# A change to a kernel

A Trainium2 kernel in raw Bass. Each change is traced through the code before it is run; then its result is given, and at the end why.

## The inputs

From the reference program:

~~~python
D_MODEL = 2048
BATCH = 1
SEQ = 512
DEPTH = 1
DEC_BATCH = 8
DEC_SEQ = 1
PAST_LEN = 2048
PAGE_SIZE = 128
N_HEADS = 16
N_KV_HEADS = 2
HEAD_DIM = 64
GROUP = N_HEADS // N_KV_HEADS
ATTN_WIDTH = N_HEADS * HEAD_DIM
KV_WIDTH = N_KV_HEADS * HEAD_DIM
WINDOW = 128
BLOCK = WINDOW
ROPE_THETA = 10000.0
CONV_WIDTH = D_MODEL // 2
CONV_K = 3
D_FF = 5632
PLE_DIM = 256
RMS_EPS = 1e-6
IN_COLS = ATTN_WIDTH + 2 * KV_WIDTH + 3 * CONV_WIDTH + 2 * D_MODEL
kernel_name = "hybrid_swa_sink_shortconv_convffn_step"
_drawn_inputs = setup_inputs
def setup_inputs(seed: int = 0) -> dict:
    key = jax.random.key(seed)
    ks = jax.random.split(key, 26)
    f32 = jnp.float32
    def nrm(k, shape, scale=1.0):
        return jax.random.normal(k, shape, f32) * scale
    def gain(k):
        return 1.0 + 0.05 * jax.random.normal(k, (DEPTH, D_MODEL), f32)
    return {
        "x_prompt": nrm(ks[0], (BATCH, SEQ, D_MODEL)),
        "x_sample": nrm(ks[1], (DEC_BATCH, DEC_SEQ, D_MODEL)),
        "state_attn_k": nrm(ks[2], (DEPTH, DEC_BATCH, WINDOW, N_KV_HEADS, HEAD_DIM)),
        "state_attn_v": nrm(ks[3], (DEPTH, DEC_BATCH, WINDOW, N_KV_HEADS, HEAD_DIM)),
        "state_conv": nrm(ks[4], (DEPTH, DEC_BATCH, CONV_K - 1, CONV_WIDTH)),
        "state_ffn_conv": nrm(ks[5], (DEPTH, DEC_BATCH, CONV_K - 1, D_FF)),
        "p_prompt": nrm(ks[6], (DEPTH, BATCH, SEQ, PLE_DIM)),
        "p_sample": nrm(ks[7], (DEPTH, DEC_BATCH, DEC_SEQ, PLE_DIM)),
        "norm_mix_pre": gain(ks[8]),
        "norm_mix_post": gain(ks[9]),
        "norm_ffn_pre": gain(ks[10]),
        "norm_ffn_post": gain(ks[11]),
        "w_in": nrm(ks[12], (DEPTH, D_MODEL, IN_COLS), D_MODEL ** -0.5),
        "attn_sinks": nrm(ks[13], (DEPTH, N_HEADS), 0.5),
        "conv_w": nrm(ks[14], (DEPTH, CONV_K, CONV_WIDTH), CONV_K ** -0.5),
        "w_attn_branch": nrm(ks[15], (DEPTH, ATTN_WIDTH, D_MODEL), ATTN_WIDTH ** -0.5),
        "w_conv_branch": nrm(ks[16], (DEPTH, CONV_WIDTH, D_MODEL), CONV_WIDTH ** -0.5),
        "b_gate": nrm(ks[17], (DEPTH, 2, D_MODEL), 0.02),
        "w_o": nrm(ks[18], (DEPTH, D_MODEL, D_MODEL), D_MODEL ** -0.5),
        "w_ffn_up": nrm(ks[19], (DEPTH, D_MODEL, 2 * D_FF), D_MODEL ** -0.5),
        "ffn_conv_w": nrm(ks[20], (DEPTH, CONV_K, D_FF), CONV_K ** -0.5),
        "ffn_conv_b": nrm(ks[21], (DEPTH, D_FF), 0.02),
        "w_ffn_down": nrm(ks[22], (DEPTH, D_FF, D_MODEL), D_FF ** -0.5),
        "w_ple": nrm(ks[23], (DEPTH, PLE_DIM, D_MODEL), PLE_DIM ** -0.5),
        "w_ple_gate": nrm(ks[24], (DEPTH, D_MODEL, D_MODEL), D_MODEL ** -0.5),
    }
def setup_inputs(seed=0):
    import zlib
    import numpy as np
    out = dict(_drawn_inputs(seed))
    spreads = {}
    factors = {'attn_sinks': 8.0, 'b_gate': 8.0, 'ffn_conv_b': 5.062}
    for name, (base, spread) in spreads.items():
        noise = np.random.default_rng([zlib.crc32(name.encode()), seed]).standard_normal(out[name].shape)
        drawn = base * np.exp(spread * noise) if base else spread * noise
        out[name] = __import__('jax').numpy.asarray(drawn.astype(out[name].dtype))
    for name, factor in factors.items():
        out[name] = (out[name] * factor).astype(out[name].dtype)
    return out
~~~

## The kernel

This version passes the check below. Parts that the changes do not touch are left out, as marked.

~~~python
from contextlib import ExitStack
import concourse.bass as bass
from concourse import mybir
import numpy as np
P = 128
D = 2048
KD = D // P
TP, TS = 512, 8
T = TP + TS
HALF = T // 2
HD, NH, NKV, GRP = 64, 16, 2, 8
KA = NH * HD // P
FF = 5632
KF = FF // P
PLE = 256
KP = PLE // P
BLK = 128
NB = TP // BLK
EPS = 1e-6
SCALE = HD ** -0.5
KH = 8
U_Q, U_CONV, U_SIG = 2, 6, 18
U_BR = 32
U_AT = U_BR + KD // 2
U_O = U_AT + KD // 2
U_UP = U_O + KD // 2
U_DOWN = U_UP + KF
DOWN_NK = (8, 8, 6)
U_GATE = U_DOWN + 8 * 3
U_END = U_GATE + KD // 2
SETS = ((0, U_BR, 8), (U_O, 8, 8), (U_UP, KF, 8),
        (U_DOWN, 8, 8), (U_DOWN + 8, 8, 8), (U_DOWN + 16, 8, 6), (U_GATE, 8, 8))
NBR = 2 * KD
PLAIN = (0, U_UP, U_GATE)
CONV_H = 14 * U_BR + 7 * (U_AT - U_BR)
BR_H = 14 * U_BR + 7 * (U_O - U_BR)
PLE_H = BR_H + 14 * (U_UP - U_O)
NPH = 8
R_CONV = U_BR + 1
R_O = R_CONV + KD // 2
R_PLE = R_O + KD // 2
NR = R_PLE + 1 + U_END - U_UP
def kind(u):
    return "g" if u < U_Q or u >= U_SIG else "q" if u < U_CONV else "CuB"[(u - U_CONV) % 3]
def gate_of(u):
    return u if u < U_Q else u - U_SIG + U_Q
ATT = {U_CONV + 7: 0, U_CONV + 10: 1, **{U_SIG + n: n + 2 for n in range(14)}}
# ... lines 48 to 53 stand in the diff
def gates_of(u):
    m = 2 * (u - U_BR)
    first = [m - 1] if u > U_BR and u != U_AT else []
    late = [LATE_GATES[u]] if u in LATE_GATES else []
    return first + late + ([m] if u not in (U_AT - 1, U_O) else [])
GATES = [m for u in range(U_BR, U_O + 1) for m in gates_of(u)]
GATE_AT = {m: p for p, m in enumerate(GATES)}
TURN = {u + 1: n for u, n in ATT.items() if u != LAST}
STORING = [u for u in range(U_BR) if kind(u) in "qgB"]
def stores_before(u):
    return sum(w < u and w % 2 == u % 2 for w in STORING)
def h_of(u, j, h=0):
    if u < U_BR:
        return 14 * u + 2 * j + h
    if u < U_O:
        return 14 * U_BR + 7 * (u - U_BR) + j
    return BR_H + 14 * (u - U_O) + 2 * j + h + (NPH if u >= U_UP else 0)
def r_of(u):
    if u < U_BR:
        return u + 1
    if u < U_O:
        return R_CONV + (u - U_BR) // 2
    return R_O + u - U_O + (1 if u >= U_UP else 0)
def unit_of(r):
    if r < R_CONV:
        return r - 1
    if r < R_O:
        return U_BR + 2 * (r - R_CONV) + 1
    return U_O + r - R_O - (1 if r > R_PLE else 0)
C_MIXPRE, C_MIXPOST, C_FFNPRE, C_FFNPOST = 0, KD, 2 * KD, 3 * KD
C_CONVW = 4 * KD
C_BGATE = C_CONVW + 3 * KA
C_FCONVW = C_BGATE + 2 * KD
C_FCONVB = C_FCONVW + 3 * KF
NCHAN = C_FCONVB + KF
def build(nc, sstream, x_in, p_in, chan_in, sinkp_in, sinks_in, cstate_in, fstate_in,
# ... lines 90 to 93 left out
    with ExitStack() as ctx:
# ... lines 95 to 100 left out
        def at(name, shape, offset, dt=f32):
# ... lines 102 to 110 left out
        def sub(name, shape, dt=f32):
            t_ = at(name, shape, o[0], dt)
            o[0] += -(-int(np.prod(shape[1:])) // 8) * 32
# ... lines 114 to 146 left out
        kT_sb = sub("kT_sb", [P, BLK + T])
        v_tok = sub("v_tok", [P, NB + 1, P])
# ... lines 149 to 167 left out
        SR = 3 * 32 + GRP
        k_cache = sub("k_cache", [P, TS, BLK])
        v_cache = sub("v_cache", [P, TS, P])
        ss_sb = sub("ss_sb", [SR, TS // 2, BLK])
# ... lines 172 to 178 left out
        q_blk = [sub(f"q_blk{i}", [P, 2, BLK]) for i in range(2)]
        before = sub("before", [P, BLK])
        half_of = sub("half_of", [P, 2, BLK])
        s_sb = sub("s_sb", [P, 4, BLK])
        pT_sb = sub("pT_sb", [P, 2, 4, BLK])
        aw = sub("aw", [P, 2, T])
# ... lines 185 to 225 left out
        SPAN = 87
# ... lines 227 to 247 left out
        pair = [ctx.enter_context(nc.psum_tensor(f"pair{i}", [P, 2, 512], f32)) for i in range(4)]
        bank = [pair[2][:, 0, :], pair[2][:, 1, :], pair[3][:, 0, :], pair[3][:, 1, :]]
        def keys_of(g, j):
            return bank[g].rearrange("p (v j s) -> p v j s", v=2, j=2)[:, :, j, :]
# ... lines 252 to 255 left out
        def both(i):
            return pair[i][:, :, 0:HALF]
# ... lines 258 to 273 left out
        def earlier(u, s=None):
# ... lines 275 to 309 left out
        PLE_S = len(SPLIT)
# ... lines 311 to 355 left out
        def halves(s, h):
            kh = SETS[s][2] // 2
            return slice(h * kh, (h + 1) * kh)
# ... lines 359 to 373 left out
        def sem(name):
            return ctx.enter_context(nc.semaphore(name))
# ... lines 376 to 396 left out
        pool_set = sem("pool_set")
# ... lines 398 to 403 left out
        v_stored = sem("v_stored")
# ... lines 405 to 427 left out
        a_rdy = sem("a_rdy")
# ... lines 429 to 491 left out
        def rows_merged(eng, rows):
            eng.wait_ge(merged_ready, rows)
        block = ctx.enter_context(nc.Block())
        @block.sync
        def _(sp):
# ... lines 497 to 513 left out
            def kv_piece(q, a, b, done):
                c = slice(a % KH * P, (a % KH + b - a) * P)
# ... lines 516 to 591 left out
            sp.wait_ge(a_rdy, 16)
# ... lines 593 to 753 left out
        def _(pe):
            def quarter_of(k):
                return s_raw[0][k // KH], s_raw[0][2 + k // KH], slice(k % KH * P, (k % KH + 1) * P)
            def x_half(k, h):
                return raw4[:, 2 * (k // KH) + h, k % KH, :]
            def square_sum():
                pe.wait_ge(sq_added, KD - 1)
                for h in range(2):
                    mm = pe.matmul(pair[1][:, h, 0:HALF], ones[:, :],
                                   sqacc1[:, h * HALF:(h + 1) * HALF], start=True, stop=True)
                mm.then_inc(sum_ready, 1)
            pe.wait_ge(pool_set, 1)
            for n in range(9):
                pe.matmul(pair[0][:, 0, 0:P], ones[:, :], ones[:, :], start=True, stop=True)
            for k in range(KD):
# ... lines 769 to 771 left out
                for n, w in enumerate(quarter_of(k)[:2]):
# ... lines 773 to 776 left out
                    for h in range(2):
                        mm = pe.matmul(pair[2 + n][:, h, 0:HALF], w[:, quarter_of(k)[2]], x_half(k, h),
                                       start=k == 0, stop=k == KD - 1, skip_group_check=True)
                mm.then_inc(kv_used, 1)
            def v_turn():
                pe.wait_ge(scaled, 4)
                for b in range(NB):
                    pe.transpose(bank[2][:, b * P:(b + 1) * P], vT_sb[:, b * P:(b + 1) * P],
                                 ident[:, :])
                pe.transpose(bank[3][0:TS, 0:P], vT_sb[:, TP:T], ident[:, :]).then_inc(v_turned, 1)
            def sample_scores():
                pe.wait_ge(qs_rdy, KA)
                pe.wait_ge(k_placed, 1)
                pe.wait_ge(kc_in, 48)
                for g in range(NKV):
                    for n in range(TS):
                        r = 32 * (2 * g + n % 2)
                        mm = pe.matmul(bank[2 * g][r:r + GRP, (n // 2) * P:(n // 2 + 1) * P],
                                       q_s[HD * g:HD * g + HD, :, n],
                                       k_cache[HD * g:HD * g + HD, n, :], start=True, stop=True)
                    mm.then_inc(sample_pe, 1)
            def sample_turn():
                pe.wait_ge(sample_dve, 3)
                for n in range(TS // 2):
                    mm = pe.transpose(bank[1][:, n * SR:(n + 1) * SR], ss_sb[:, n, :],
                                      ident[0:SR, 0:SR])
                mm.then_inc(sample_pe, 1)
            def sample_values():
                pe.wait_ge(sample_dve, 4)
                for g in range(NKV):
                    for n in range(TS):
                        r = 32 * (2 * g + n % 2)
                        mm = pe.matmul(bank[0][HD * g:HD * g + HD, n * TS:(n + 1) * TS],
                                       v_cache[:, n, HD * g:HD * g + HD], pTs_sb[:, n // 2, r:r + GRP],
                                       start=True, stop=True)
                mm.then_inc(sample_pe, 1)
            def scores(n):
                blk, w = step_of(n)
                pe.wait_ge(q_in[n % 2], 16 * (n // 2 + 1))
                if n == 0:
# ... lines 817 to 832 stand in the diff
            def values(n):
                blk = step_of(n)[0]
# ... lines 835 to 846 stand in the diff
                    return {0: v_turn}
                if u == U_CONV + 3:
                    return {0: sample_scores}
                if u == U_CONV + 4:
                    return {0: sample_turn, 3: sample_values}
                here = {}
                if u in TURN or u in ATT:
                    here[-1] = lambda: (scores(ATT[u]) if u in ATT else None,
                                        values(TURN[u]) if u in TURN else None)
                if u in ATT:
                    here[4] = lambda: turn(ATT[u])
                if u == LAST:
                    here[5] = lambda: values(ATT[u])
                return here
            banks = [(0, 0), (0, 1), (1, 0), (1, 1)]
            def bank_of(j, parity):
                a, b = banks[(parity, 3, parity, 2, parity, 3, parity)[j]]
                return pair[a][:, b, 0:HALF]
            def banks_free(s, u, j, parity):
                copies = 1 - earlier(u, s)
                if j == 0 and not (isinstance(u, int) and u < 2):
                    pe.wait_ge(c21_out, u - 1)
                if j == 1 and not (isinstance(u, int) and u == 0):
                    pe.wait_ge(c12_out, u)
                if j == 2:
                    pe.wait_ge(r1_out, u + copies)
                if j == 3 and not (isinstance(u, int) and u == 0):
                    pe.wait_ge(c11_out, u)
                if j == 4:
                    pe.wait_ge(r2_out, u + copies)
                if j == 5:
                    pe.wait_ge(r5_out, u + copies)
                if j == 6:
                    pe.wait_ge(c22_out, u + 1)
                if isinstance(u, int) and u - 1 in PLAIN and j == 3:
# ... lines 882 to 884 left out
            def x_sum(n):
# ... lines 886 to 888 left out
                for h in range(2):
                    mm = pe.matmul(pair[2][:, h, 0:HALF], ones[:, :],
                                   sq_x[n % 7][:, h * HALF:(h + 1) * HALF],
                                   start=n == 0, stop=False, skip_group_check=True)
                mm.then_inc(xsq_summed, 1)
            def rest_of_sum():
                pe.wait_ge(sq_added, KD - 1 + KD - 7)
                for h in range(2):
                    mm = pe.matmul(pair[2][:, h, 0:HALF], ones[:, :],
                                   sq_sum[:, h * HALF:(h + 1) * HALF],
                                   start=False, stop=True, skip_group_check=True)
                mm.then_inc(sum_ready, 1)
            def plain_unit(s, also={}):
# ... lines 902 to 911 left out
                for k in range(nk * 2):
# ... lines 913 to 921 left out
                    for row, n, h in blocks(k):
# ... lines 923 to 927 left out
                        mm = pe.matmul(pair[a][:, b, 0:HALF],
                                       s_raw[r % 2][2 * n + k // KH][:, row % KH * P:(row % KH + 1) * P], src,
                                       start=row == 0, stop=row == nk * 2 - 1, skip_group_check=True)
                    if k >= 2:
                        mm.then_inc(v_used, 1)
                    if k in also:
                        also[k]()
            def split_plain_unit():
                pe.wait_ge(root_rdy, 1)
                for k in range(KD):
# ... lines 938 to 946 left out
                    for (wt, r), (n, h, b) in order:
                        mm = pe.matmul(pair[h][:, b, 0:HALF],
# ... lines 949 to 951 left out
                                       stop=k == KD - 1 and r is x_lo, skip_group_check=True)
                        if k == KD - 1 and r is x_lo and (n, h) == (0, 0):
                            mm.then_inc(v_used, 1)
                    if k >= 3:
                        mm.then_inc(v_used, 1)
            def raw_product(s, u, j, parity):
# ... lines 958 to 963 left out
                for h in range(2):
# ... lines 965 to 981 left out
                    for kk in range(kh):
# ... lines 983 to 985 left out
                        mm = pe.matmul(out, w[:, kk * P:kk * P + P], src[:, k, :],
                                       start=j in (0, 1, 3) and k == 0, stop=k == nk - 1,
                                       skip_group_check=True)
                    mm.then_inc(v_used, 1)
# ... lines 990 to 1002 left out
            def split_product(s, u, j, parity, weights):
# ... lines 1004 to 1008 left out
                for h in range(2):
# ... lines 1010 to 1012 left out
                    for kk in range(kh):
                        k = h * kh + kk
                        for n, (wt, r) in enumerate(((v_hi, hi), (v_hi, lo), (v_lo, hi))):
                            mm = pe.matmul(out, wt[:, slot, kk * P:kk * P + P], r[:, k, :],
                                           start=j in (0, 1, 3) and k == 0 and n == 0,
                                           stop=k == nk - 1 and n == 2,
                                           skip_group_check=True)
                    mm.then_inc(v_used, 1)
# ... lines 1021 to 1038 left out
            def half_sums(phase):
                pe.wait_ge(sq_h_added, added_squares(phase, 31))
                pe.matmul(pair[2][:, 1, 0:HALF], ones[:, :], sq_acc[:, 1, :],
                          start=True, stop=True).then_inc(half_rdy, 1)
                pe.matmul(pair[2][:, 0, 0:HALF], ones[:, :], sq_acc[:, 0, :],
                          start=True, stop=False)
            def last_square(phase):
                pe.wait_ge(sq_h_rdy, 32 * phase + 32)
                pe.matmul(pair[2][:, 0, 0:HALF], ones[:, :], sq_h[:, 1, :],
                          start=False, stop=True).then_inc(half_rdy, 1)
            def token_sums(h, squares, first, last):
                for b, t in enumerate(SPANS):
                    mm = pe.matmul(pair[2][0:SPAN, h, 504 + b:505 + b], squares[:, t:t + SPAN], ones[:, 0:1],
                                   start=first and b == 0, stop=last, skip_group_check=True)
                if last:
                    mm.then_inc(half_rdy, 1)
            def spread(h):
                pe.wait_ge(inverted, 2 - h)
                for b, t in enumerate(SPANS):
                    mm = pe.matmul(pair[2][:, h, t:t + SPAN],
                                   inv[0:SPAN, 3 * h + b:3 * h + b + 1].to_broadcast([SPAN, P]),
                                   spread_id[0:SPAN, 0:SPAN], start=True, stop=True, skip_group_check=True)
                mm.then_inc(half_rdy, 1)
            def ple_tile(t):
# ... lines 1063 to 1075 left out
                for kk in range(KP):
                    w = slice((2 * (t % 2) + kk) * P, (2 * (t % 2) + kk + 1) * P)
                    for n, (wt, r) in enumerate(((v_hi, p_hi), (v_hi, p_lo), (v_lo, p_hi))):
                        for h in range(2):
                            mm = pe.matmul(pair[acc][:, h, 0:HALF], wt[:, (PLE_S + i) % 4, w],
                                           r[:, kk, h * HALF:(h + 1) * HALF],
                                           start=kk == 0 and n == 0, stop=kk == KP - 1 and n == 2)
                mm.then_inc(v_used if t % 2 else ple_done, 1)
# ... lines 1084 to 1087 left out
            def branch_unit(u):
                hi, lo = (cf_hi, cf_lo) if u < U_AT else (af_hi, af_lo)
                for j in range(7):
# ... lines 1091 to 1096 left out
                    for k in range(KC):
                        for i, (wt, r) in enumerate(((v_hi, hi[j]), (v_hi, lo[j]), (v_lo, hi[j]))):
                            mm = pe.matmul(out, wt[:, n % 4, k * P:k * P + P], r[:, k, :],
                                           start=j in (0, 1, 3) and k == 0 and i == 0,
                                           stop=k == KC - 1 and i == 2, skip_group_check=True)
                    mm.then_inc(v_used, 1)
# ... lines 1103 to 1113 left out
            for s in range(2, S_GATE + 1):
                if s == S_GATE:
# ... lines 1116 to 1118 left out
                    for n in range(2):
                        pe.matmul(pair[3][:, 1, 0:HALF], ones[:, :], chan[:, 0:HALF], start=True, stop=True)
# ... lines 1121 to 1124 left out
                    pe.matmul(pair[3][:, 1, 0:HALF], ones[:, :], chan[:, 0:HALF], start=True, stop=True)
# ... lines 1126 to 1128 left out
        def _(act):
            def warm(func, n):
                nc.scalar.activation(table_out[:, n:n + 1], chan[:, 0:1], func)
            def root(n):
                act.wait_ge(sum_ready, n + 1)
                act.wait_ge(pool_set, 2)
                nc.scalar.activation(two(rstd[:, :]), both(2 if n else 1), ACT.Sqrt, scale=1.0 / D,
                                     bias=eps).then_inc(root_rdy, 1)
            def half_root(phase, h):
                if phase == 0:
                    act.wait_ge(half_rdy, 2 - h)
                    nc.scalar.activation(rstd[:, h * HALF:(h + 1) * HALF], pair[2][:, h, 0:HALF], ACT.Sqrt,
# ... lines 1141 to 1143 left out
                nc.scalar.activation(inv[0:SPAN, 3 * h:3 * h + 3], pair[2][0:SPAN, h, 504:507], ACT.Sqrt,
# ... lines 1145 to 1162 left out
            act.wait_ge(pool_set, 1)
# ... lines 1164 to 1221 left out
            def copied(u, j, dst, done):
                act.wait_ge(v_used, h_of(u, j, 1) + 1)
                a, b = ((0, u % 2), (1, 1), (0, u % 2))[j]
                nc.scalar.activation(dst, pair[a][:, b, 0:HALF], ACT.Copy).then_inc(done, 1)
            def fourth(u, dst):
                act.wait_ge(v_used, h_of(u, 6, 1) + 1)
                nc.scalar.activation(dst, pair[0][:, u % 2, 0:HALF], ACT.Copy).then_inc(c21_out, 1)
# ... lines 1229 to 1271 left out
            def plain_unit(s, d11, d12, d22, d21):
# ... lines 1273 to 1283 left out
                for dst, (a, b), done in ((d11, (3, 0) if u else (0, 1), c11_out), (d12, (1, 1), c12_out),
# ... lines 1285 to 1287 left out
                    nc.scalar.activation(dst, pair[a][:, b, 0:HALF], ACT.Copy).then_inc(done, 1)
# ... lines 1289 to 1329 left out
            def y_square(u, m):
# ... lines 1331 to 1336 left out
                if u == U_UP - 1 and m == 3:
                    act.wait_ge(v_used, h_of(u, 6, 1) + 1)
                    src = pair[0][:, u % 2, 0:HALF]
# ... lines 1340 to 1364 left out
                return evac
            def p_high():
                act.wait_ge(p_ready, 16)
                for k in range(KP):
                    nc.scalar.activation(p_hi[:, k, :], p_raw[:, k, :], ACT.Copy).then_inc(p_split_hi, 1)
            def wo_evac(u, i):
                y_evac(True, True)(u, i)
                if u == U_UP - 1 and i == 7:
                    p_high()
            def sigmoid_g(u, n):
                if u == 0:
                    act.wait_ge(scaled, n + 1)
                for e in ((c11_out, c12_out), (c22_out, c21_out))[n]:
                    act.wait_ge(e, u + 1)
                i = gate_of(u)
                act.wait_ge(bias_half, 1)
                nc.scalar.activation(d_h[u % 2][:, n, :], d_h[u % 2][:, n, :], ACT.Tanh, scale=0.5,
                                     bias=chan[:, C_BGATE + KD * n + i:C_BGATE + KD * n + i + 1])\
                  .then_inc(gate_rdy, 1)
            def exponentials(n):
                act.wait_ge(m_ready, n + 1)
                if n:
                    act.wait_ge(pT_ready, n)
                for h in range(4):
                    nc.scalar.activation(s_sb[:, h, :], current(h // 2)[:, h % 2, :], ACT.Exp, scale=SCALE,
                                         bias=small[:, 1, h:h + 1],
                                         accum_out=small[:, 3, h:h + 1])
                nc.scalar.activation(small[:, 4, 0:4], small[:, 2, 0:4], ACT.Exp)\
                  .then_inc(e_ready, 1)
            def attention_out(n):
                blk, w = step_of(n)
                if blk == 0:
                    act.wait_ge(as_rdy, 1)
                    if w:
# ... lines 1399 to 1406 stand in the diff
                    act.wait_ge(z_rdy, 2 * m + n + 1)
                    if m:
                        act.wait_ge(cf_stored, 16 * m)
                    c = C_CONVW + 2 * KA + 2 * m + n
                    nc.scalar.activation(cv[n][:, 0:TP], d_h[(U_CONV + 3 * m + 1) % 2][:, n, 0:TP],
                                         ACT.Copy, scale=chan[:, c:c + 1]).then_inc(conv_tap, 1)
            def sample_scaled():
                act.wait_ge(sample_pe, 2)
                act.wait_ge(pool_set, 5)
                for r in (64, 96):
                    nc.scalar.activation(ss_sb[r:r + GRP, :, :],
                                         bank[2][r:r + GRP, :].rearrange("p (n s) -> p n s", n=TS // 2),
                                         ACT.Copy, scale=SCALE).then_inc(sample_act, 1)
            def sample_exp():
                act.wait_ge(sample_dve, 2)
                nc.scalar.activation(ss_sb[:, :, :], ss_sb[:, :, :], ACT.Exp).then_inc(sample_act, 1)
                nc.scalar.activation(small[0:SR, 2, 0:4], small[0:SR, 1, 0:4], ACT.Exp)\
                  .then_inc(sample_act, 1)
            def h_evac(u, i):
                d, k = d_h[u % 2], kind(u)
                late = 7 if u == 1 else 0
                if i == 0 and 1 < u < U_CONV + 3:
                    fourth(u - 1, d_h[(u - 1) % 2][:, 1, 0:HALF])
                if u and kind(u - 1) == "g" and i - late in (0, 1):
                    sigmoid_g(u - 1, i - late)
                if i == (0 if is_first(u) else 1):
                    if stores_before(u):
                        act.wait_ge(h_stored[u % 2], 16 * stores_before(u))
                    if k == "B":
                        act.wait_ge(z_rdy, 2 * ((u - U_CONV) // 3) + 2)
                    if U_CONV + 3 <= u <= U_SIG + 1 and kind(u - 2) == "u":
                        act.wait_ge(cv_rdy, 2 * ((u - 2 - U_CONV) // 3) + 1)
                    copied(u, 0, d[:, 0, 0:HALF], r1_out)
                if i == 3:
# ... lines 1441 to 1644 left out
            def last_sigmoids():
# ... lines 1646 to 1651 left out
                nc.scalar.activation(d[:, 1, 0:HALF], pair[0][:, u % 2, 0:HALF], ACT.Sigmoid)\
# ... lines 1653 to 1655 left out
        def _(dve):
# ... lines 1657 to 1705 left out
                dve.tensor_tensor(x_tile(k), x_tile(k), two(rstd[:, :]), ALU.mult).then_inc(h_rdy, 1)
            def states():
                dve.wait_ge(tab_ready, 16 * 7)
                for nb, wcol, state, dst in ((KA, C_CONVW, cst_sb, cs_s), (KF, C_FCONVW, fst_sb, fs_s)):
                    if nb == KF:
                        dve.wait_ge(state_done, 1)
                    for j, o_ in ((0, dst), (1, cst_tmp)):
                        st.done(dve.tensor_tensor(
                            o_[:, 0:nb, :], state[:, :, :, j],
                            chan[:, wcol + nb * j:wcol + nb * (j + 1)].unsqueeze(2)
                            .to_broadcast([P, nb, TS]), ALU.mult))
                    st.wait()
                    dve.tensor_tensor(dst[:, 0:nb, :], dst[:, 0:nb, :], cst_tmp[:, 0:nb, :],
                                      ALU.add).then_inc(state_done, 1)
            def kv_evac(n):
                dve.wait_ge(kv_used, KD)
                dve.tensor_tensor(two((k_in, vT_sb)[n][:, :]), both(2 + n), two(rstd[:, :]), ALU.mult)\
                   .then_inc(scaled, 1)
            def sine(r):
                dve.wait_ge(rope_in[r % 2], 64 * (r // 2 + 1))
                if r == 0:
                    dve.wait_ge(tab_ready, 16 * 7)
                dve.tensor_tensor(rope_s[r % 2][:, :], rope_s[r % 2][:, :], sin[:, :], ALU.mult)\
                   .then_inc(rope_mul, 1)
            def cosine(r):
                src = d_h[(U_Q + r // 2) % 2][:, r % 2, :] if r < KA else k_in[:, :]
                dve.wait_ge(rope_in[r % 2], 64 * (r // 2 + 1))
                dve.tensor_tensor(src, src, cos[:, :], ALU.mult).then_inc(rope_mul, 1)
            def turn_q(r):
                src = d_h[(U_Q + r // 2) % 2][:, r % 2, :] if r < KA else k_in[:, :]
                dst = src if r < KA else kT_sb[:, BLK:BLK + T]
                dve.wait_ge(rope_mul, 2 * r + 2)
                dve.tensor_tensor(dst, src, rope_s[r % 2][:, :], ALU.add).then_inc(rope_done, 1)
            def q_sample(r):
                dve.wait_ge(rope_done, r + 1)
# ... lines 1741 to 1748 stand in the diff
                dve.tensor_copy(k_cache[:, :, 0], kT_sb[:, BLK + TP:BLK + T]).then_inc(k_placed, 1)
            sm = small[0:SR, :, 0:TS // 2]
            def per_row(col):
                return sm[:, col, :].unsqueeze(2).to_broadcast([SR, TS // 2, BLK])
            def sample_max():
                dve.wait_ge(sample_pe, 1)
                dve.wait_ge(pool_set, 5)
                for r in (0, 32):
                    st.done(dve.tensor_scalar(ss_sb[r:r + GRP, :, :],
                                              bank[0][r:r + GRP, :].rearrange("p (n s) -> p n s", n=TS // 2),
                                              SCALE, None, ALU.mult))
                st.wait()
                dve.wait_ge(sample_act, 2)
                st.done(dve.tensor_reduce(sm[:, 0, :], ss_sb[:, :, :], AX.X, ALU.max))
            def sample_shift():
                st.wait()
                st.done(dve.tensor_scalar(sm[:, 0, :], sm[:, 0, :], sinks[0:SR, :], None, ALU.max))
                st.wait()
                dve.tensor_scalar(sm[:, 1, :], sm[:, 0, :], -1.0, sinks[0:SR, :], ALU.mult, ALU.add)\
                   .then_inc(sample_dve, 1)
                dve.tensor_tensor(ss_sb[:, :, :], ss_sb[:, :, :], per_row(0), ALU.subtract)\
                   .then_inc(sample_dve, 1)
            def sample_prob():
                dve.wait_ge(sample_act, 4)
                st.done(dve.tensor_reduce(sm[:, 3, :], ss_sb[:, :, :], AX.X, ALU.add))
                st.wait()
                st.done(dve.tensor_tensor(sm[:, 3, :], sm[:, 3, :], sm[:, 2, :], ALU.add))
                st.wait()
                st.done(dve.reciprocal(sm[:, 4, :], sm[:, 3, :]))
                st.wait()
                dve.tensor_tensor(ss_sb[:, :, :], ss_sb[:, :, :], per_row(4), ALU.mult)\
                   .then_inc(sample_dve, 1)
            def sample_turned():
                dve.wait_ge(sample_pe, 3)
                dve.tensor_copy(pTs_sb[:, :, :],
                                bank[1][:, 0:TS // 2 * SR].rearrange("p (a b) -> p a b", a=TS // 2))\
                   .then_inc(sample_dve, 1)
            def sample_out():
                dve.wait_ge(sample_pe, 4)
                dve.tensor_copy(as_st[:, :, :],
                                bank[0][:, 0:TS * GRP].rearrange("p (n t) -> p t n", n=TS))\
                   .then_inc(as_rdy, 1)
            def wrap(n, g):
# ... lines 1792 to 1794 left out
                here = before[:, :].unsqueeze(1).to_broadcast([P, 2, BLK])
                data = previous(g) if first_key(n) == 0 else here
                dve.copy_predicated(current(g), here.bitcast(mybir.dt.uint32), data).then_inc(wrapped, 1)
            def shifts(n):
                w = step_of(n)[1]
                sk = sinkp[:, 4 * w:4 * w + 4]
                for g in range(NKV):
# ... lines 1802 to 1811 left out
            def probabilities(n):
# ... lines 1813 to 1818 left out
                dve.tensor_tensor(s_sb[:, :, :], s_sb[:, :, :],
                                  small[:, 5, 0:4].unsqueeze(2).to_broadcast([P, 4, BLK]),
                                  ALU.mult).then_inc(prob_ready, 1)
            def turned(n):
# ... lines 1823 to 1825 left out
                for j in range(2):
                    dve.tensor_tensor(pT_sb[:, j, :, :], bank[3].rearrange("p (h s) -> p h s", h=4),
                                      half_of[:, j, :].unsqueeze(1).to_broadcast([P, 4, BLK]),
# ... lines 1829 to 1883 left out
            def attention_form(w, j):
                to = last_forms if w == 3 else cv_forms
                b11, b12, b21, b22 = aw[:, 0, 0:HALF], aw[:, 0, HALF:T], aw[:, 1, 0:HALF], aw[:, 1, HALF:T]
                if j == 1:
                    dve.wait_ge(a_rdy, 4 * w + 4)
# ... lines 1889 to 1999 left out
            def x_bank(u):
                return pair[0][:, u % 2, 0:HALF]
            y_bank, z_bank = pair[1][:, 0, 0:HALF], pair[1][:, 1, 0:HALF]
# ... lines 2003 to 2471 left out
            def last_x():
# ... lines 2473 to 2478 left out
                def half_product(k, h):
                    row = y_sb[:, k, h * HALF:(h + 1) * HALF]
                    return dve.scalar_tensor_tensor(out=row, in0=row, scalar=gain(k),
                                                    in1=pair[2][:, h, 0:HALF], op0=ALU.mult, op1=ALU.mult)
# ... lines 2483 to 2639 left out
            dve.wait_ge(pool_set, 7)
# ... lines 2641 to 2705 left out
        def _(pool):
            pool.memset(ones[:, :], 1.0).then_inc(pool_set, 1)
            pool.memset(eps, EPS).then_inc(pool_set, 1)
            pool.memset(kT_sb[:, 0:BLK], 0.0).then_inc(pool_set, 1)
            pool.memset(v_tok[:, 0, :], 0.0).then_inc(pool_set, 1)
# ... lines 2711 to 2725 left out
            def first_part(u):
                w, h = max(u - 2, U_BR - 1), u % 2
                c = slice(h * 4 * P, (h + 1) * 4 * P)
                pool.wait_ge(v_lo_rdy, s_of(w, 1, h) + 1)
                pool.wait_ge(s2_done, sums_of(w, h))
                pool.dma_start(s_one[:, c], sstream[r_of(u), 2, :, c]).then_inc(s1_pair[h], 16)
            def second_part(u):
                h = u % 2
                c = slice(h * 4 * P, (h + 1) * 4 * P)
                pool.wait_ge(s1_pair[h], 32 * ((u - U_BR) // 2) + 16)
                pool.dma_start(s_one[:, c], sstream[r_of(u), 3, :, c], accum_op=ALU.add).then_inc(s1_pair[h], 16)
            def half_turn(r):
                u = U_Q + r // 2
                if r < KA:
                    for n in ((c11_out, c12_out), (c22_out, c21_out))[r % 2]:
                        pool.wait_ge(n, u + 1)
                    src = d_h[u % 2][:, r % 2, :]
                else:
                    src = k_in
                if r >= 2:
                    pool.wait_ge(rope_done, r - 1)
                for to, of in ((0, 32), (32, 0), (64, 96), (96, 64)):
                    pool.dma_start(rope_s[r % 2][to:to + 32, :], src[of:of + 32, :])\
                        .then_inc(rope_in[r % 2], 16)
            add_first_sum(2)
            for u in range(U_Q, U_CONV):
                add_first_sum(u + 1)
                if u == U_Q:
                    pool.wait_ge(h_rdy, KD)
                    pool.wait_ge(scaled, 4)
                    pool.memset(sq_acc[:, :, :], 0.0).then_inc(sq_h_added, 1)
                    pool.dma_start(vT_out, vT_sb[:, TP - BLK:T]).then_inc(tail_out, 16)
                half_turn(2 * (u - U_Q))
                half_turn(2 * (u - U_Q) + 1)
            add_first_sum(U_CONV + 1)
            half_turn(KA)
            add_first_sum(U_CONV + 2)
            pool.wait_ge(rope_done, KA + 1)
# ... lines 2764 to 2770 stand in the diff
            pool.dma_start(v_cache[0:1, :, :], v_new[:, :]).then_inc(kc_in, 16)
            pool.memset(ss_sb[:, :, :], 0.0).then_inc(pool_set, 1)
            add_first_sum(U_CONV + 4)
            add_first_sum(U_CONV + 5)
            pool.wait_ge(as_rdy, 1)
            def q_load(n):
                blk, w = step_of(n)
                pool.dma_start(q_blk[n % 2][:, :, :],
                               q_scr[:, 2 * w:2 * w + 2, blk * BLK:(blk + 1) * BLK])\
                    .then_inc(q_in[n % 2], 16)
            for i in range(2):
                pool.wait_ge(h_stored[i], 16 * stores_before(U_CONV + i))
            pool.dma_start(before[:, :], mask_in[:, 0, :]).then_inc(mask_ready, 16)
            pool.dma_start(half_of[:, :, :], mask_in[:, 1:3, :]).then_inc(mask_ready, 16)
            q_load(0)
            q_load(1)
            for n in range(16):
                if n + 2 < 16:
                    pool.wait_ge(sc_ready, 2 * n + 2)
                    q_load(n + 2)
                if n == 2:
                    add_first_sum(U_SIG + 1)
                if n == 14:
                    first_part(U_BR)
                    first_part(U_BR + 1)
                    second_part(U_BR)
                    second_part(U_BR + 1)
                if n % 4 == 3:
                    w = n // 4
                    if w == 3:
                        first_part(U_BR + 2)
                        second_part(U_BR + 2)
                        first_part(U_BR + 3)
                        second_part(U_BR + 3)
                    pool.wait_ge(af_rdy, 4 * w + 4)
                    pool.dma_start(af_scr[0:4, :, w, :].rearrange("n p t -> p n t"),
                                   aw.rearrange("p r (h t) -> p (r h) t", h=2)).then_inc(af_stored, 16)
# ... lines 2808 to 2820 left out
            for z in fzb:
                pool.memset(z[:, 0:2], 0.0).then_inc(pool_set, 1)
# ... lines 2823 to 2828 left out
def kernel(**inputs):
    import concourse.bacc as bacc
    from concourse.bass_utils import run_bass_kernel_spmd
    v = {n: np.asarray(a) for n, a in inputs.items()}
    f = np.float32
    pairs = np.concatenate([np.r_[HD * t:HD * t + HD, HD * (t + GRP):HD * (t + GRP) + HD]
                            for t in range(GRP)])
    w_in, up, down = v["w_in"][0], v["w_ffn_up"][0], v["w_ffn_down"][0]
    qw, kvw = w_in[:, 0:NH * HD], w_in[:, NH * HD:NH * HD + 2 * P]
    c0 = NH * HD + 2 * P
    cw = KA * P
    def quads(w1, w2, k1, k2):
        nk, nt = len(k1), w1.shape[1] // P
        out = np.zeros((nt, 4, P, KH * P), f)
        for n, (w, k) in enumerate(((w1, k1), (w1, k2), (w2, k1), (w2, k2))):
            rows = np.concatenate([w[P * b:P * b + P] for b in k])
            out[:, n, :, :nk * P] = (rows.reshape(nk, P, nt, P).transpose(2, 1, 0, 3)
# ... lines 2846 to 2859 left out
    conv = np.stack([pairs_of(w_in[:, c0 + o:c0 + o + cw]) for o in (cw, 2 * cw, 0)], 1)
    sparts = [quads(kvw[:, 0:P], kvw[:, P:2 * P], lower, upper), gates[0:U_Q], pairs_of(qw[:, pairs]),
              conv.reshape(-1, 4, P, KH * P), gates[U_Q:],
              conv_pairs(v["w_conv_branch"][0]), conv_pairs(v["w_attn_branch"][0][pairs]),
              pairs_of(v["w_o"][0]), ple, quads(up[:, :FF], up[:, FF:], lower, upper)]
    for c, nk in enumerate(DOWN_NK):
        sparts.append(quads(tiles(down, 0), tiles(down, 1), range(16 * c, 16 * c + nk),
                            range(16 * c + nk, 16 * c + 2 * nk)))
    sparts.append(pairs_of(v["w_ple_gate"][0]))
    sstream = np.concatenate(sparts)
    def fmajor(a):
        return a.T.reshape(a.shape[1] // P, P, a.shape[0]).transpose(1, 0, 2)
    def cols(a):
        return a.reshape(a.shape[0], -1, P).transpose(2, 0, 1).reshape(P, -1)
    x = fmajor(np.concatenate([v["x_prompt"][0], v["x_sample"][:, 0]]))
    p = fmajor(np.concatenate([v["p_prompt"][0, 0], v["p_sample"][0, :, 0]]))
    chan = np.concatenate([cols(v["norm_mix_pre"]), cols(v["norm_mix_post"]),
                           cols(v["norm_ffn_pre"]), cols(v["norm_ffn_post"]),
                           cols(v["conv_w"][0]), cols(v["b_gate"][0]),
                           cols(v["ffn_conv_w"][0]), cols(v["ffn_conv_b"])], 1)
    sk = v["attn_sinks"][0].reshape(NKV, 4, 2)
    sinkp = np.broadcast_to(sk.transpose(1, 0, 2).reshape(1, NH), (P, NH))
    sinks = np.zeros((P, 1), f)
    for quadrant in range(4):
        g0 = GRP * (quadrant // 2)
        sinks[32 * quadrant:32 * quadrant + GRP, 0] = v["attn_sinks"][0][g0:g0 + GRP]
    def state(a, k):
        return a.reshape(TS, 2, k, P).transpose(3, 2, 0, 1)
    ks = v["state_attn_k"][0].reshape(TS, BLK, P)
    vs = v["state_attn_v"][0].reshape(TS, BLK, P)
    eye = np.eye(P, dtype=f)
    inv = (f(10000.0) ** (-np.arange(HD // 2, dtype=f) / f(HD // 2))).astype(f)
    pos = np.concatenate([np.arange(TP), np.full(TS, 2048)]).astype(f)
    ang = (pos[None, :] * inv[:, None]).astype(f)
# ... lines 2894 to 2900 stand in the diff
        kcache=ks[:, 1:].transpose(2, 0, 1), vcache=vs[:, 1:].transpose(1, 0, 2),
        kstate=ks[:, 1:], vstate=vs[:, 1:],
        cst1=v["state_conv"][0][:, 1], fst1=v["state_ffn_conv"][0][:, 1],
        ident=eye, rots=rots, mask=mask.astype(f))
    outs = dict(y=(KD, P, T), kT=(P, BLK + TS), vT=(P, BLK + TS), ctail=(P, KA, TS + 2),
                ftail=(P, KF, TS + 2), kold=(TS, BLK - 1, P), vold=(TS, BLK - 1, P),
                cold=(TS, KA * P), fold=(TS, FF))
    nc = bacc.Bacc("TRN2", target_bir_lowering=False, num_devices=1)
    arrays, args = {}, []
    for name, a in feeds.items():
        arrays[f"in_{name}"] = np.ascontiguousarray(a)
        args.append(nc.dram_tensor(f"in_{name}", list(a.shape), mybir.dt.from_np(a.dtype),
                                   kind="ExternalInput").ap())
    for name, shape in outs.items():
        args.append(nc.dram_tensor(f"out_{name}", list(shape), mybir.dt.float32,
                                   kind="ExternalOutput").ap())
    build(nc, *args)
    r = run_bass_kernel_spmd(nc, [arrays], core_ids=[0]).results[0]
    g = {n: np.asarray(r[f"out_{n}"]) for n in outs}
    def tmajor(a):
        return a.transpose(2, 1, 0).reshape(a.shape[2], -1)
    y = g["y"].reshape(D, T).T
    kt, vt = g["kT"].T, g["vT"].T
    ct, ft = tmajor(g["ctail"]), tmajor(g["ftail"])
    def new_state(old, new):
        return np.concatenate([old, new], 1)
    kn, vn = (new_state(o, t[BLK:, None]).reshape(1, TS, BLK, NKV, HD)
              for o, t in ((g["kold"], kt), (g["vold"], vt)))
    cn, fn = (new_state(o[:, None], t[2:, None])[None] for o, t in ((g["cold"], ct), (g["fold"], ft)))
    c = np.ascontiguousarray
    return (c(y[:TP])[None], c(y[TP:])[:, None],
            c(kt[:BLK]).reshape(1, 1, BLK, NKV, HD), c(vt[:BLK]).reshape(1, 1, BLK, NKV, HD),
            c(ct[:2])[None, None], c(ft[:2])[None, None], kn, vn, cn, fn)
~~~

## The check

Each version is built for the chip and then run in the instruction-level simulator with its race detector on. The run must end, and the outputs must be finite and agree with the reference within bounds. A version can fail by a data race, a semaphore race, a deadlock, NaN or inf, wrong values, a read of memory that it has not written, or a refusal by the build. The simulator fills memory that was never written with NaN and refuses most reads of bytes that still belong to an earlier tile.

## Change 1, to the kernel above

~~~diff
--- before.py
+++ after.py
@@ -48,6 +48,11 @@
 LAST = max(ATT)
 def first_key(n):
     return BLK if n % 4 == 0 else 0
+HB64 = BLK // 2
+def window(n, i):
+    if n < 2:
+        return first_key(n), 2 * BLK
+    return max(first_key(n), HB64 * i), BLK + HB64 * (i + 1)
 def step_of(n):
     return n % 4, n // 4
 LATE_GATES = {U_AT + 2: KD - 2, U_AT + 4: KD - 1}
@@ -817,16 +822,19 @@
                     pe.wait_ge(as_rdy, 1)
                 else:
                     pe.wait_ge(e_ready, n)
-                key = first_key(n)
                 for g in range(NKV):
                     for v in range(2):
-                        mm = pe.matmul(bank[g][:, v * 256 + key:(v + 1) * 256],
-                                       q_blk[n % 2][HD * g:HD * g + HD, v, :],
-                                       kT_sb[HD * g:HD * g + HD, blk * BLK + key:(blk + 2) * BLK],
-                                       start=True, stop=True)
+                        for i in range(2):
+                            a, b = window(n, i)
+                            mm = pe.matmul(bank[g][HB64 * i:HB64 * i + HB64, v * 256 + a:v * 256 + b],
+                                           q_blk[n % 2][HD * g:HD * g + HD, v, HB64 * i:HB64 * i + HB64],
+                                           kT_sb[HD * g:HD * g + HD, blk * BLK + a:blk * BLK + b],
+                                           start=True, stop=True)
                     mm.then_inc(sc_ready, 1)
             def turn(n):
                 pe.wait_ge(prob_ready, n + 1)
+                if n:
+                    pe.wait_ge(a_rdy, n)
                 for h in range(4):
                     mm = pe.transpose(bank[3][:, h * BLK:(h + 1) * BLK], s_sb[:, h, :], ident[:, :])
                 mm.then_inc(pT_ready, 1)
@@ -835,12 +843,16 @@
                 pe.wait_ge(pT_out, 2 * n + 2)
                 if n:
                     pe.wait_ge(a_rdy, n)
-                j0 = first_key(n) // BLK
-                for g in range(NKV):
-                    for j in range(j0, 2):
-                        mm = pe.matmul(bank[2][HD * g:HD * g + HD, 0:2 * BLK],
-                                       v_tok[:, blk + j, HD * g:HD * g + HD],
-                                       pT_sb[:, j, 2 * g:2 * g + 2, :], start=(j == j0), stop=(j == 1))
+                rows = [slice(HB64 * i, HB64 * i + HB64) for i in range(2)]
+                for i in range(2):
+                    for g in range(NKV):
+                        pe.matmul(pair[3][HD * g:HD * g + HD, i, 0:BLK], v_tok[:, blk, HD * g:HD * g + HD],
+                                  pT_sb[:, 0, 2 * g:2 * g + 2, rows[i]], start=True, stop=i == 0 and blk == 0)
+                for i in range(0 if blk else 1, 2):
+                    for g in range(NKV):
+                        mm = pe.matmul(pair[3][HD * g:HD * g + HD, i, 0:BLK],
+                                       v_tok[rows[i], blk - 1 + 2 * i, HD * g:HD * g + HD],
+                                       pT_sb[rows[i], 1, 2 * g:2 * g + 2, rows[i]], start=False, stop=True)
                 mm.then_inc(pv_ready, 1)
             def between(u):
                 if u == U_CONV + 1:
@@ -1399,8 +1411,8 @@
                         act.wait_ge(af_stored, 32 * w)
                     nc.scalar.activation(aw[:, :, TP:T], as_st[:, 2 * w:2 * w + 2, :], ACT.Copy)
                 act.wait_ge(pv_ready, n + 1)
-                nc.scalar.activation(aw[:, :, blk * BLK:(blk + 1) * BLK],
-                                     bank[2][:, 0:256].rearrange("p (v s) -> p v s", v=2),
+                nc.scalar.activation(aw[:, :, blk * BLK:(blk + 1) * BLK].rearrange("p v (i s) -> p i v s", i=2),
+                                     pair[3][:, :, 0:BLK].rearrange("p i (v s) -> p i v s", v=2),
                                      ACT.Copy).then_inc(a_rdy, 1)
             def conv_first(m):
                 for n in range(2):
@@ -1741,8 +1753,11 @@
                 dve.tensor_copy(q_s[:, r, :], d_h[(U_Q + r // 2) % 2][:, r % 2, TP:T]).then_inc(qs_rdy, 1)
             def v_tokens():
                 dve.wait_ge(v_turned, 1)
-                dve.tensor_copy(v_tok[:, 1:NB + 1, :], bank[2].rearrange("p (b s) -> p b s", b=NB))\
-                   .then_inc(v_stored, 1)
+                dve.wait_ge(pool_set, 4)
+                for i in range(2):
+                    k = slice(HB64 * i, HB64 * i + HB64)
+                    dve.tensor_copy(v_tok[k, i:NB + i, :], bank[2][k, :].rearrange("p (b s) -> p b s", b=NB))\
+                       .then_inc(v_stored, 1)
                 dve.tensor_copy(v_new[:, :], bank[3][0:TS, 0:P]).then_inc(v_stored, 1)
             def place_k():
                 dve.wait_ge(rope_done, KA + 1)
@@ -2764,7 +2779,7 @@
             pool.dma_start(kT_out, kT_sb[:, TP:BLK + T]).then_inc(tail_out, 16)
             pool.dma_start(k_cache[:, :, 1:BLK], kcache_in).then_inc(kc_in, 16)
             add_first_sum(U_CONV + 3)
-            pool.wait_ge(v_stored, 2)
+            pool.wait_ge(v_stored, 3)
             pool.wait_ge(state_done, 2)
             pool.wait_ge(tail_out, 32)
             pool.dma_start(v_cache[1:BLK, :, :], vcache_in).then_inc(kc_in, 16)
@@ -2894,7 +2909,9 @@
     rots = np.stack([np.tile(np.cos(ang), (4, 1)),
                      np.tile(np.concatenate([-np.sin(ang), np.sin(ang)]), (2, 1))]).astype(f)
     qi, ci = np.arange(BLK)[:, None], np.arange(BLK)[None, :]
-    mask = np.stack([np.where(ci > qi, -1e30, 0.0), qi > ci, qi <= ci], 1)
+    low = qi < HB64
+    mask = np.stack([np.where(ci > qi, -1e30, 0.0), np.where(low, qi <= ci, qi > ci),
+                     np.where(low, qi > ci, qi <= ci)], 1)
     feeds = dict(
         sstream=sstream, x=x, p=p, chan=chan, sinkp=sinkp, sinks=sinks,
         cstate=state(v["state_conv"][0], KA), fstate=state(v["state_ffn_conv"][0], KF),
~~~

### Trace

1. The hunks, in order.
- Hunk 1 adds `HB64 = 64` and `window(n, i)`, a key range per query half.
- Hunk 2 splits each score matmul into two 64-query matmuls into `bank[g]` and adds `pe.wait_ge(a_rdy, n)` to `turn`.
- Hunk 3 rewrites `values`: outputs go to `pair[3][.., i, 0:BLK]`, which is `bank[2]` for i=0 and `bank[3]` for i=1; a K=128 pass is followed by a K=64 pass on `rows[i]`.
- Hunk 4 makes `attention_out` read `pair[3][:, :, 0:BLK]`, both banks.
- Hunk 5 copies `bank[2]` into `v_tok` in two partition halves, adds `dve.wait_ge(pool_set, 4)`, and raises `v_stored` to three increments per call.
- Hunk 6 raises the Pool wait to `v_stored >= 3`.
- Hunk 7 changes the two `half_of` masks on the host.

2. Score windows by hand. For n=0 the window is (128, 256) for both i; for n=1 it is (0, 256); n=2 gives (0, 192) and (64, 256); n=4 gives (128, 192) and (128, 256); n=15 equals n=2. Are the skipped columns read unwritten? After n=1 all 512 columns of `bank[0]` and `bank[1]` have been written on all 128 partitions, so skipped columns hold old finite scores. For queries below 64, the skipped current keys 64..127 have `ci > qi`, so `copy_predicated(current(g), here..., data)` replaces them. For queries from 64 up, the skipped previous keys 0..63 are taken only where `ci > qi >= 64`, which never holds. Each matmul has `start=True, stop=True`, so clearing bits costs no sum. Output start partitions 0 and 64 are legal column tiles. The scores keep their values.

3. New layout of `v_tok`. Lower keys of prompt block b go to slot b (`i:NB+i` = 0:4), and upper keys go to slot b+1 (1:5). Slot `blk` therefore holds the lower keys of the current block and the upper keys of the previous one. The upper half of slot 0 is the zero from `pool.memset(v_tok[:, 0, :], 0.0)`, the fourth `pool_set` increment, and `dve.wait_ge(pool_set, 4)` orders the lower-half overwrite after it. The lower half of slot 4 is never written. Pass 2 reads slot `blk-1` with rows 0:64 (slots 0..2) and slot `blk+1` with rows 64:128 (slots 1..4, upper half only), so nothing unwritten is read.

4. Masks. With key index `qi` on partitions and query `ci`, form 0 is lower keys with `qi <= ci` (current) and upper keys with `qi > ci` (previous), which matches slot `blk`. Form 1 is lower keys with `qi > ci` (previous) and upper keys with `qi <= ci` (current). Lower keys with `qi > ci` need queries below 64, which is i=0 with slot `blk-1`. Upper keys with `qi <= ci` need queries from 64 up, which is i=1 with slot `blk+1`. At blk=0 the previous-block terms meet zero V or are skipped. The sum covers every key once.

5. PSUM groups in `values`. g=0 writes partitions 0..63 and g=1 writes 64..127, so the quadrants differ and the Trainium skill, PSUM — Partial Sum Buffer, says `first_mm` clears only the quadrants written. `stop=i == 0 and blk == 0` closes the i=0 groups, which have no second pass at blk=0. In pass 2 the two row tiles write different banks: rows 0:64 into `bank[2]` and rows 64:128 into `bank[3]`. Columns are (v, s) with 2×64 = 128, which matches the rearranges of hunk 4. The single `pv_ready` increment sits on the last matmul, and matmuls complete in program order. This part holds.

6. `bank[3]` shared between `turn` and `values`. `values(n)` waits `pT_out >= 2n+2`, so both reads of `turned(n)` are finished before it writes `bank[3]`. `turn(n)` overwrites `bank[3]` and now waits `a_rdy >= n`, the ScalarE read of `attention_out(n-1)`. Can that wait close a cycle? `values(n-1)` is issued at slot -1 of a unit no later than `turn(n)` at slot 4: n=1 has values(0) at u=14 and turn(1) at u=16, and n=3 has both at u=19. At `LAST` = 31, turn(15) waits a_rdy 15, and values(15) at slot 5 already waited for the same value. The position of `attention_out` inside `h_evac` is in lines left out; the printed lines show no cycle.

7. `v_stored` and the Pool. `v_tokens` increments it to 1 (i=0), 2 (i=1) and 3 (`v_new`). The Pool wait moves to 3 and still covers the `v_new` read by `dma_start(v_cache[0:1, :, :], v_new[:, :])`. Any other waiter on `v_stored` is in lines left out, and the diff changes none.

8. Is the PE read of `v_tok` ordered after both copies? The printed chain: `sample_values` waits `sample_dve >= 4`, which `sample_turned` gives after `sample_prob`. Before that, `sample_scores` waits `kc_in >= 48`, three DMAs of 16: the `k_cache` load, the `v_cache[1:BLK]` load and the `v_cache[0:1]` load. The last two are issued after `pool.wait_ge(v_stored, 3)`. `sample_scores` runs at u=9 and `values(0)` at u=14, so every `values` follows all three copies.

9. Reuse of `bank[2]` and `bank[3]` after `v_tokens`. `sample_scores` writes `bank[2]` for g=1, behind the same `kc_in >= 48` wait, so both half reads are complete. The `v_new` read of `bank[3]` is covered the same way before turn(0). Neighbouring VectorE instructions in `v_tokens` each have one PSUM input and write disjoint bytes, so the two-SBUF-input hang rule of the Trainium skill, VectorE: DVE Perf Modes, does not apply. Input and output of each copy start on the same partition, 0 or 64.

10. Last use of `bank[3]`. `attention_out(15)` now reads `bank[3]` too. The next printed writer of `pair[3][:, 1, 0:HALF]` is the warm-up at `S_GATE`, far later, while `sp.wait_ge(a_rdy, 16)` and `attention_form` with `a_rdy >= 16` stand upstream. `ple_tile` with `pair[acc]` comes after the attention branch, which consumes those forms. Operands of the new matmuls are multi-dimensional moving patterns of 128 elements, whose dim 0 steps partitions; lhsT and rhs both start at partition 0 or both at 64, as the tile position requires.

11. Weighing. The arithmetic of windows, slots and masks agrees, no unwritten byte is read, and each new shared bank has a wait. The riskiest new access is the transpose of `turn(n)` into `bank[3]` while ScalarE may still read the i=1 result there; `pe.wait_ge(a_rdy, n)` closes it. A possible deadlock from that wait, or a check on the interleaved groups, rests on nothing printed. The forecast is a pass.

Verdict before the run: it passes the check (chance of passing: 77 in 100).

### Result

The version passed the check. It also gave the right result on a Trainium2 chip.

## Why change 1 passed

A near version failed with a data race:

~~~text
PsumBankConflict: PSUM bank conflict (core 0): PE WRITE(pair3) and the earlier PE WRITE(pair3) both use PSUM bank 6, partitions 0-31, and nothing orders them: the earlier instruction is PE instruction #2915 and engine PE is only synchronized with PE instructions through #2864. PSUM collision: two Tensor Engine matmuls from different row tiles (stationary operands at SBUF partitions 0 and 64, tiling mode 64x64) write the same PSUM bank quadrant (partitions 0-63 and 0-63) without ordering. The PE array runs different row tiles of one tiling mode concurrently; on trn2 this is NRT error 1004 (PSUM_COLLISION) at 4 or more fp32 columns per matmul and silently wrong sums at 1-2 columns.
[cut]
~~~

From that version to this one:

~~~diff
--- before.py
+++ after.py
@@ -834,4 +834,6 @@
             def turn(n):
                 pe.wait_ge(prob_ready, n + 1)
+                if n:
+                    pe.wait_ge(a_rdy, n)
                 for h in range(4):
                     mm = pe.transpose(bank[3][:, h * BLK:(h + 1) * BLK], s_sb[:, h, :], ident[:, :])
@@ -842,15 +844,14 @@
                 if n:
                     pe.wait_ge(a_rdy, n)
-                out = bank[2][:, 0:2 * BLK].rearrange("p (v s) -> p v s", v=2)
-                for g in range(NKV):
-                    pe.matmul(bank[2][HD * g:HD * g + HD, 0:2 * BLK], v_tok[:, blk, HD * g:HD * g + HD],
-                              pT_sb[:, 0, 2 * g:2 * g + 2, :], start=True, stop=False, skip_group_check=True)
+                rows = [slice(HB64 * i, HB64 * i + HB64) for i in range(2)]
+                for i in range(2):
+                    for g in range(NKV):
+                        pe.matmul(pair[3][HD * g:HD * g + HD, i, 0:BLK], v_tok[:, blk, HD * g:HD * g + HD],
+                                  pT_sb[:, 0, 2 * g:2 * g + 2, rows[i]], start=True, stop=i == 0 and blk == 0)
                 for i in range(0 if blk else 1, 2):
-                    k = slice(HB64 * i, HB64 * i + HB64)
                     for g in range(NKV):
-                        mm = pe.matmul(out[HD * g:HD * g + HD, :, k],
-                                       v_tok[k, blk - 1 + 2 * i, HD * g:HD * g + HD],
-                                       pT_sb[k, 1, 2 * g:2 * g + 2, k], start=False, stop=True,
-                                       skip_group_check=True)
+                        mm = pe.matmul(pair[3][HD * g:HD * g + HD, i, 0:BLK],
+                                       v_tok[rows[i], blk - 1 + 2 * i, HD * g:HD * g + HD],
+                                       pT_sb[rows[i], 1, 2 * g:2 * g + 2, rows[i]], start=False, stop=True)
                 mm.then_inc(pv_ready, 1)
             def between(u):
@@ -1411,6 +1412,6 @@
                     nc.scalar.activation(aw[:, :, TP:T], as_st[:, 2 * w:2 * w + 2, :], ACT.Copy)
                 act.wait_ge(pv_ready, n + 1)
-                nc.scalar.activation(aw[:, :, blk * BLK:(blk + 1) * BLK],
-                                     bank[2][:, 0:256].rearrange("p (v s) -> p v s", v=2),
+                nc.scalar.activation(aw[:, :, blk * BLK:(blk + 1) * BLK].rearrange("p v (i s) -> p i v s", i=2),
+                                     pair[3][:, :, 0:BLK].rearrange("p i (v s) -> p i v s", v=2),
                                      ACT.Copy).then_inc(a_rdy, 1)
             def conv_first(m):
~~~

The riskiest place is the second pass of `values`. Its K=64 matmuls take the stationary operand `v_tok[rows[i], ...]` from SBUF partition 0 for i=0 and from partition 64 for i=1, so they are two row tiles. The deciding rule is in the message and in the Trainium skill, PSUM — Partial Sum Buffer: different row tiles of one tiling mode run concurrently and must not write one bank and quadrant without ordering.

The near version sent both halves to `out[HD * g:HD * g + HD, :, k]`, disjoint columns of `bank[2]` on the same partitions. The message names that shape: operands at partitions 0 and 64, mode 64x64, partitions 0-63 of bank 6 in `pair3`. Among the printed matmuls, only i=0 and i=1 at g=0 of that second pass fit: both write partitions 0-63 of `bank[2]`, which is `pair[3][:, 0, :]`, from operands at partitions 0 and 64. The near version on a chip is not run.

Here `pair[3][HD * g:HD * g + HD, i, 0:BLK]` gives each row tile its own bank. The original `values` used all 128 rows of `v_tok`, so it had no row tiles.

The i=1 result now sits in `bank[3]`, which `turn` overwrites. `pe.wait_ge(a_rdy, n)` holds those transposes until `attention_out(n-1)` has read it.

The trace in hindsight. Step 5 decided it: in pass 2, rows 0:64 write `bank[2]` and rows 64:128 write `bank[3]`. It gave the fact without naming the collision rule. Step 6 closed the reuse of `bank[3]` with `a_rdy`.

One statement of step 10 is too wide. The moving patterns of 128 elements are those of `values`; the new score matmuls move a slice of `kT_sb` of 64, 128, 192 or 256 columns, as `window(n, i)` gives. This does not touch the result.

Step 6 rested on left-out lines for the place of `attention_out` in `h_evac`, step 7 for other waiters on `v_stored`, and step 10 for later writers of `bank[3]`, such as `ple_tile`. Step 8 counted the `v_cache[1:BLK]` load on `kc_in` from the diff's context. The pass settles the two doubts of step 11: the new wait closes no cycle, and the check accepts the interleaved groups.

To carry over. When a change splits a matmul's contraction into pieces of one tiling mode whose operands start at different SBUF partitions, such as 0 and 64, check that the pieces write different PSUM banks or quadrants, or are ordered by a semaphore wait or an explicit drain; disjoint columns of one bank and quadrant are not enough. When the split takes a second bank, check that the bank's other writers wait for the new read.
